# A change to a kernel

A Trainium2 kernel in raw Bass. Each change is traced through the code before it is run; then its result is given, and at the end why.

## The inputs

From the reference program:

~~~python
D_MODEL = 1024
BATCH = 1
SEQ = 128
DEPTH = 2
DEC_BATCH = 1
DEC_SEQ = 1024
PAST_LEN = 128
GRID_W = 64
GROUP_W = 256
D_MIX = 4 * GROUP_W
HEAD_DIM = 64
A_HEADS = 4
CHUNK = 128
C_Q_HEADS = 4
C_KV_HEADS = 2
C_GROUPS = C_Q_HEADS // C_KV_HEADS
WINDOW = 128
QBLK = 128
D_HEADS = 4
WIN_R = 8
WIN_C = 16
CONV_W = 3
ROPE_BASE = 10000.0
EPS = 1e-6
NEG = -1e30
SPLIT_SIZES = (GROUP_W, GROUP_W, GROUP_W,
               GROUP_W, GROUP_W, GROUP_W, GROUP_W,
               C_Q_HEADS * HEAD_DIM, C_KV_HEADS * HEAD_DIM, C_KV_HEADS * HEAD_DIM, GROUP_W,
               D_HEADS * HEAD_DIM, D_HEADS * HEAD_DIM, D_HEADS * HEAD_DIM, GROUP_W)
D_IN = 7 * GROUP_W + (C_Q_HEADS + 2 * C_KV_HEADS) * HEAD_DIM + GROUP_W + 3 * D_HEADS * HEAD_DIM + GROUP_W
kernel_name = 'hybrid_diffusion_denoise_step'
_drawn_inputs = setup_inputs
def setup_inputs(seed: int = 0) -> dict:
    key = jax.random.key(seed)
    ks = jax.random.split(key, 20)
    nrm = jax.random.normal
    f32 = jnp.float32
    return {
        'x_prompt': nrm(ks[0], (BATCH, SEQ, D_MODEL), f32),
        'x_sample': nrm(ks[1], (DEC_BATCH, DEC_SEQ, D_MODEL), f32),
        'cache_c_k': nrm(ks[2], (DEC_BATCH, DEPTH, PAST_LEN, C_KV_HEADS, HEAD_DIM), f32),
        'cache_c_v': nrm(ks[3], (DEC_BATCH, DEPTH, PAST_LEN, C_KV_HEADS, HEAD_DIM), f32),
        'cache_d_k': nrm(ks[4], (DEC_BATCH, DEPTH, PAST_LEN, D_HEADS, HEAD_DIM), f32),
        'cache_d_v': nrm(ks[5], (DEC_BATCH, DEPTH, PAST_LEN, D_HEADS, HEAD_DIM), f32),
        'c': nrm(ks[6], (DEC_BATCH, D_MODEL), f32),
        'c_ctx': nrm(ks[7], (D_MODEL,), f32),
        'norm_g': 1.0 + 0.02 * nrm(ks[8], (DEPTH, D_MODEL), f32),
        'w_mod': 0.5 * D_MODEL ** -0.5 * nrm(ks[9], (DEPTH, D_MODEL, 3 * D_MODEL), f32),
        'b_mod': 0.02 * nrm(ks[10], (DEPTH, 3 * D_MODEL), f32),
        'w_in': D_MODEL ** -0.5 * nrm(ks[11], (DEPTH, D_MODEL, D_IN), f32),
        'w_out': D_MIX ** -0.5 * nrm(ks[12], (DEPTH, D_MIX, D_MODEL), f32),
        'w_s': CHUNK ** -0.5 * nrm(ks[13], (DEPTH, A_HEADS, CHUNK, CHUNK), f32),
        'b_s': 1.0 + 0.02 * nrm(ks[14], (DEPTH, A_HEADS, CHUNK), f32),
        'w_conv': CONV_W ** -0.5 * nrm(ks[15], (DEPTH, CONV_W, GROUP_W), f32),
        'sink': 0.5 * nrm(ks[16], (DEPTH, C_Q_HEADS), f32),
        'rpb': 0.1 * nrm(ks[17], (DEPTH, D_HEADS, 2 * WIN_R - 1, 2 * WIN_C - 1), f32),
        'final_g': 1.0 + 0.02 * nrm(ks[18], (D_MODEL,), f32),
    }
def setup_inputs(seed=0):
    import zlib
    import numpy as np
    out = dict(_drawn_inputs(seed))
    spreads = {}
    factors = {'cache_c_k': 8.0,
     'cache_c_v': 7.693,
     'cache_d_k': 6.697,
     'cache_d_v': 5.416,
     'norm_g': 2.882,
     'b_s': 8.0,
     'sink': 64.0,
     'rpb': 64.0,
     'final_g': 2.874}
    for name, (base, spread) in spreads.items():
        noise = np.random.default_rng([zlib.crc32(name.encode()), seed]).standard_normal(out[name].shape)
        drawn = base * np.exp(spread * noise) if base else spread * noise
        out[name] = __import__('jax').numpy.asarray(drawn.astype(out[name].dtype))
    for name, factor in factors.items():
        out[name] = (out[name] * factor).astype(out[name].dtype)
    return out
~~~

## The kernel

This version passes the check below. Parts that the changes do not touch are left out, as marked.

~~~python
from collections import namedtuple
from contextlib import ExitStack
import numpy as np
import concourse.bass as bass
from concourse import mybir
F32 = mybir.dt.float32
F32R = mybir.dt.float32r
I32 = mybir.dt.int32
ALU = mybir.AluOpType
ACT = mybir.ActivationFunctionType
AX_X = mybir.AxisListType.X
P = 128
D_MODEL = 1024
DEPTH = 2
SEQ = 128
DEC_SEQ = 1024
T = DEC_SEQ + SEQ
KT = D_MODEL // P
CH = 384
NCH = T // CH
TT = T // P
# ... lines 22 to 37 left out
NO = {x: n for n, x in enumerate(TILES)}
N_TILES = N_IN + KT
STEPS = [(n, c) for c in range(NCH) for n in range(2)] + [(n, c) for n in range(2, N_IN) for c in range(NCH)]
OUT_STEPS = [(f, c) for f in range(KT) for c in range(2)] + [(f, 2) for f in range(KT)]
# ... lines 42 to 74 left out
def build(nc, xT, cond, w_mod, w_mod0, b_mod, norm_g, final_g, w_tiles, w_sT, b_s, w_conv, sink, rpb,
          cckT, ccv, cdkT, cdv, ident_c, rope_c, band_c, row_c, col_c, yT, sckT, scvT, sdkT, sdvT):
    with ExitStack() as ctx:
        def sb(name, shape, dt=F32):
            return ctx.enter_context(nc.sbuf_tensor(name, shape, dt))
        def sem(name):
            return ctx.enter_context(nc.semaphore(name))
# ... lines 82 to 84 left out
        xy = sb("xy", [P, KT, T])
        slots = sb("slots", [P, 11, T])
# ... lines 87 to 99 left out
        ones = sb("ones", [P, P])
        silu = sb("silu", [P, KT, 2])
        fin_g = sb("fin_g", [P, KT])
# ... lines 103 to 106 left out
        psum = ctx.enter_context(nc.psum_tensor("psum", [P, 8, 512], F32))
        qC, kC, qD, kD = (lambda t: slots[:, t]), slots[:, 2], (lambda t: slots[:, 4 + t]), (lambda t: slots[:, 6 + t])
        vC = slots[:, 3].rearrange("p (t d) -> p t d", t=TT)
        vA = slots[:, 8:10].rearrange("p a n -> p (a n)").rearrange("p (t d) -> p t d", t=TT)
        def vD(t):
            at = slots[:, 0:2] if t else slots[:, 8:10]
# ... lines 113 to 123 left out
        swapped = slots[:, 9, 0:DEC_SEQ]
        x_new = slots[:, 0:2]
        BANK_A = 6
        LAT, CTX = slice(0, DEC_SEQ), slice(DEC_SEQ, T)
        def chunks(ap):
            return ap.rearrange("p (c n) -> p c n", c=NCH)
        diag = slots[:, 8].rearrange("p (t n) -> p t n", t=TT)
        RSTD_BANK = 3
        def norm_sums(tiles):
            for t in tiles:
                last = nc.tensor.matmul(psum[:, BANK_A, t:t + 1], squares[:, t * P:(t + 1) * P], ones[:, 0:1],
                                        start=True, stop=True)
            return last
        def rsqrt(own, settle, out, v, s0, s1):
            own(nc.vector.tensor_scalar(s0.bitcast(I32), v.bitcast(I32), 1, None, ALU.arith_shift_right))
            settle()
            own(nc.vector.tensor_scalar(out.bitcast(I32), s0.bitcast(I32), -1, RSQRT_MAGIC, ALU.mult, ALU.add))
            settle()
            for _ in range(3):
                own(nc.vector.scalar_tensor_tensor(s0, out, -0.5, out, ALU.mult, ALU.mult))
                settle()
                own(nc.vector.tensor_tensor(s1, s0, v, ALU.mult))
                settle()
                own(nc.vector.scalar_tensor_tensor(out, s1, 1.5, out, ALU.add, ALU.mult))
                settle()
        def norm_rsqrt(own, settle, lo, hi):
            ms, rstd = small[:, 0, lo:hi], small[:, 1, lo:hi]
            own(nc.vector.tensor_scalar(ms, psum[:, BANK_A, lo:hi], 1.0 / D_MODEL, EPS, ALU.mult, ALU.add))
            settle()
            rsqrt(own, settle, rstd, ms, small[:, 2, lo:hi], small[:, 3, lo:hi])
        consts_in = sem("consts_in")
        x_in = [sem(f"x_in{k}") for k in range(KT)]
        masks_in = sem("masks_in")
        mod_taken = sem("mod_taken")
        pro_half = sem("pro_half")
        wmod_in = [sem(f"wmod_in{i}") for i in range(3)]
        cond_tanh = sem("cond_tanh")
        cond_ready = sem("cond_ready")
        wmod_used = sem("wmod_used")
        modrow_ready = sem("modrow_ready")
        modT_ready = sem("modT_ready")
        x_squared = sem("x_squared")
        squares_added = sem("squares_added")
        pro_step = sem("pro_step")
        pro_norm = [sem("pro_" + x) for x in ("diag_ready", "rstd_ready")]
        pro_ones, pro_sums = sem("pro_ones"), sem("pro_sums")
        CONSTS = 4
        pro_copied = sem("pro_copied")
# ... lines 172 to 176 left out
        each = ["scaled", "h_hi_ready", "h_lo_ready",
# ... lines 178 to 182 left out
                "y_hi_ready", "y_lo_ready", "x_chunk", "x_saved", "x_sq", "sq_added",
                "sums_ready", "diag_ready", "rstd_ready"]
        Signals = namedtuple("Signals", both + each)
        for_both = [sem(n) for n in both]
        signals = [Signals(*for_both, *[sem(f"{n}_{layer}") for n in each]) for layer in range(DEPTH)]
# ... lines 188 to 197 left out
        def load_weights(sp, layer, w):
            s = signals[layer]
            loaded = (s.w_loaded0, s.w_loaded1, s.w_loaded2, s.w_loaded3)[raw_at(w)]
            sp.dma_start(RAW[raw_at(w)], w_tiles[layer, w if w < N_TILES else w - KT]).then_inc(loaded, 16)
        def high_half(act, layer, w, halves=(0, 1)):
            s = signals[layer]
            loaded = (s.w_loaded0, s.w_loaded1, s.w_loaded2, s.w_loaded3)[raw_at(w)]
            act.wait_ge(loaded, 16 * loads_until(layer, w))
            for a, b in [w_halves(w)[i] for i in halves]:
                nc.scalar.copy(w_hi[:, w % 2, a:b], RAW[raw_at(w)][:, a:b]).then_inc(s.hi_ready, 1)
        def low_half(pool, layer, w):
            s = signals[layer]
            for i, (a, b) in enumerate(w_halves(w)):
# ... lines 211 to 213 left out
        def pieces(c):
            if c < NCH - 1:
                return [(slice(c * CH, (c + 1) * CH), 0)]
            return [(slice(c * CH, DEC_SEQ), 0), (CTX, 1)]
        def cols_of(c):
            return slice(c * CH, (c + 1) * CH)
# ... lines 220 to 270 left out
        LAST = DEPTH - 1
        mod_rows = (xy[:, 0, 0:D_MODEL], xy[:, 1, 0:D_MODEL])
        mod_part = (xy[:, 2, 0:D_MODEL], xy[:, 3, 0:D_MODEL])
        mod_row = (xy[:, 2, D_MODEL:T], xy[:, 3, D_MODEL:T])
# ... lines 275 to 277 left out
        def mod_at(layer, g):
            if g not in (MOD_AT[KT:2 * KT] if layer == LAST else MOD_AT):
                return None
            return 3 * KT + MOD_AT.index(g) - KT if layer == LAST else MOD_AT.index(g)
        def of_third(layer, g, table):
            if g not in table or (layer == LAST and table[g][0] != 1):
                return None
            return (3 if layer == LAST else table[g][0]), table[g][1]
        def sum_at(layer, g):
            return of_third(layer, g, SUM_AT)
        def turn_mod_at(layer, g):
            return of_third(layer, g, TURN_MOD_AT)
        S_AT = ({12 + 2 * j: (2 * j, 2 * j + 1) for j in range(9)}
                | {30 + 2 * j: (18 + 2 * j, 19 + 2 * j) for j in range(4)} | {38: (26,)}
                | {42 + 2 * j: (27 + 2 * j, 28 + 2 * j) for j in range(4)} | {50: (35,)})
        V_AT = {s + 2: pairs for s, pairs in S_AT.items()}
        S_STEP = {p: s for s, pairs in S_AT.items() for p in pairs}
        def units_of(pairs):
            return [2 * p + r for p in pairs for r in range(2)]
        def unit_bank(u):
            return BANK_S + u % PROBS
        def values_at(p):
            return slice(p % 2 * P, p % 2 * P + P)
        CV_AT = {7 + q: q for q in range(3)}
        DV_AT = {25 + j: (0, j) for j in range(6)} | {37 + j: (1, j) for j in range(6)}
        AV_AT = {46 + q: q for q in range(6)}
        MIX_AT = {56 + q: q for q in range(6)}
        ROPE_AT = {6: 0, 9: 1, 15: 2}
        ROPED = (slots[:, 2, LAT], slots[:, 0, LAT], slots[:, 1, LAT])
        ROPE_TILE = (NO["ck", 0], NO["cq", 0], NO["cq", 1])
        tanh_slot = {("cz", 0): 8, ("cz", 1): 8, ("dz", 0): 5, ("dz", 1): 3, ("az", 0): 2, ("az", 1): 2,
                     ("bz", 0): 10, ("bz", 1): 10}
        raw_slot = {("ck", 0): 2, ("cq", 0): 0, ("cq", 1): 1, ("dk", 0): 6, ("dk", 1): 7, ("dq", 0): 4, ("dq", 1): 5,
                    ("av", 0): 3, ("av", 1): 10, ("bc", 0): 2, ("bc", 1): 4, ("cv", 0): 10}
        conv_slot = (3, 6)
        dv_pair = ((10, 0), (10, 2))
        def v_group(t, q):
            return slots[:, dv_pair[t][q // 2], (q % 2) * 512:(q % 2) * 512 + 512]
        def v_source(t, n):
            if n == V_CTX:
                return slots[:, dv_pair[t][0], CTX]
            return v_group(t, n // N_BLK)[:, (n % N_BLK) * P:(n % N_BLK + 1) * P]
        V_GROUPS = [range(3 * j, min(3 * j + 3, V_CTX + 1)) for j in range(6)]
        Y_ORDER = [4, 5, 6, 7, 2, 3, 0, 1]
        DONE = {at: g + 1 for g, at in enumerate(STEPS)}
        N_STEPS = OUT_0 + len(OUT_STEPS)
        ENDS = ([DONE[n, NCH - 1] - 1 for n in range(N_IN)] + [OUT_0 + 2 * f + 1 for f in range(KT)]
                + [OUT_0 + 2 * KT + f for f in range(KT)])
# ... lines 326 to 331 stand in the diff
        def rstd_at(c):
            return psum[:, SPREAD[c], 0:CH]
        def scaled_at(c, k):
            banks = SCALED[c == 2]
            return psum[:, banks[(KT * c + k) % len(banks)], 0:CH]
        def part_of(c, cols):
            return slice(cols.start - c * CH, cols.stop - c * CH)
        def squares_in(st):
            return sum(f > 0 for f, _ in OUT_STEPS[:st + 1])
        def square_at(f, c):
            return slots[:, 9 + f % 2, cols_of(c)]
        def read_count(n):
            return 1 if n == 0 else n
        def part_read(s, eng, n, c=NCH - 1):
            eng.wait_ge((s.free0, s.free1, s.free2)[c], read_count(n))
        stage = slots[:, :, :].rearrange("p a n -> p (a n)")
        MOD_W = 2 * D_MODEL
        wmod_sb = stage[:, 0:3 * MOD_W].rearrange("p (b n) -> p b n", b=3)
        modrow = flat_prob[:, T:T + 768].rearrange("p (b n) -> p b n", b=3)
        vectors = stage[:, 3 * MOD_W:6 * T]
        silu_c = vectors[:, 0:KT * 32].rearrange("p (k m) -> p k m", k=KT)
        cond_sb = vectors[:, 256:256 + 2 * KT].rearrange("p (k c) -> p k c", c=2)
        tanh_c = vectors[:, 272:272 + 2 * KT].rearrange("p (k c) -> p k c", c=2)
        bmod_sb = vectors[:, 288:288 + 24 * DEPTH].rearrange("p (l n) -> p l n", l=DEPTH)
        square_of = lambda k: slots[:, 10 if k % 2 else 7]
        first_rstd = slots[:, 6]
        first_scaled = (slots[:, 9], slots[:, 10])
        AHEAD = 3
        HALVES = ([(slice(0, 2 * CH), 0)], pieces(NCH - 1))
        ROW_BANK, TURN_BANK, SUM_BANK = 6, 7, 0
        def first_parts(k):
            return [pieces(c) for c in range(NCH)] if k == 0 else HALVES
        def first_count(k, i):
            return sum(len(first_parts(j)) for j in range(k)) + i + 1
        def sync_start(sp):
            sp.dma_start(cond_sb, cond).then_inc(consts_in, 16)
            sp.dma_start(ident[:, :], ident_c).then_inc(consts_in, 16)
            sp.dma_start(bmod_sb, b_mod).then_inc(consts_in, 16)
            sp.dma_start(layer_g[:, :, :], norm_g).then_inc(consts_in, 16)
            for k in range(KT):
                sp.dma_start(xy[:, k], xT[k]).then_inc(x_in[k], 16)
            for k in range(KT):
                if k >= 3:
                    sp.wait_ge(wmod_used, k - 2)
                sp.dma_start(wmod_sb[:, k % 3], w_mod0[k]).then_inc(wmod_in[k % 3], 16)
# ... lines 377 to 380 left out
            sp.dma_start(fin_g[:, :], final_g).then_inc(masks_in, 16)
        def pool_start(pool):
            low_half(pool, 0, 0)
            pool.wait_ge(pro_norm[0], TT)
            low_half(pool, 0, 1)
            pool.wait_ge(masks_in, 16 * 3)
        def scalar_start(act):
            def copy_row(k):
# ... lines 389 to 391 left out
                nc.scalar.copy(modrow[:, k % AHEAD], psum[:, ROW_BANK, 0:2 * P]).then_inc(modrow_ready, 1)
            def make_high(k, i):
                act.wait_ge(signals[0].scaled, first_count(k, i))
# ... lines 395 to 397 left out
                last.then_inc(signals[0].h_hi_ready, 1)
            act.wait_ge(consts_in, 16 * CONSTS)
            nc.scalar.activation(tanh_c, cond_sb, ACT.Tanh, scale=0.5).then_inc(cond_tanh, 1)
            for k in range(KT):
# ... lines 402 to 404 left out
                nc.scalar.activation(square_of(k) if k else squares, xy[:, k], ACT.Square).then_inc(x_squared, 1)
# ... lines 406 to 410 left out
            def copy_rstd(c):
                act.wait_ge(pro_norm[1], 3 * (c + 1))
                nc.scalar.copy(first_rstd[:, cols_of(c)], psum[:, RSTD_BANK + c, 0:CH]).then_inc(pro_copied, 1)
# ... lines 414 to 425 left out
        def tensor_start(pe):
            s = signals[0]
# ... lines 428 to 445 left out
            def spread(c):
                for t in range(3 * c, 3 * c + 3):
                    pe.wait_ge(pro_norm[0], t + 1)
                    nc.tensor.matmul(psum[:, RSTD_BANK + c, (t % 3) * P:(t % 3 + 1) * P], ones[:, :], diag[:, t],
                                     start=True, stop=True).then_inc(pro_norm[1], 1)
            def project(k, c):
# ... lines 452 to 455 left out
                for n in range(2):
# ... lines 457 to 460 left out
                    for w, h in ((w_hi, h_hi), (w_hi, h_lo), (w_lo, h_hi)):
                        last = nc.tensor.matmul(psum[:, 3 * n + c, 0:CH], w[:, n, k, :], h[:, k, cols_of(c)],
# ... lines 463 to 466 left out
                    if (k, c, n) == (KT // 2 - 1, NCH - 1, 1):
                        last.then_inc(pro_half, 1)
            def sums(c):
                pe.wait_ge(squares_added, KT - 2 + c + 1)
                for t in range(3 * c, 3 * c + 3):
                    nc.tensor.matmul(psum[:, SUM_BANK, t:t + 1], squares[:, t * P:(t + 1) * P], ones[:, 0:1],
# ... lines 473 to 484 left out
            for c in range(NCH):
# ... lines 486 to 494 left out
        def vector_start(dve):
            s = signals[0]
# ... lines 497 to 502 left out
            def take_mods(k):
# ... lines 504 to 512 left out
                own(nc.vector.tensor_scalar(mods[:, 0, KT + k], mods[:, 0, KT + k], 1.0, layer_g[:, 0, k:k + 1],
                                            ALU.add, ALU.mult))
                settle()
            def make_scaled(k, i):
                if k >= 2:
                    dve.wait_ge(s.h_lo_ready, first_count(k - 2, len(first_parts(k - 2)) - 1))
                for cols, cnd in first_parts(k)[i]:
                    last = nc.vector.scalar_tensor_tensor(first_scaled[k % 2][:, cols], xy[:, k, cols],
                                                          mods[:, 0, KT + k, cnd:cnd + 1], first_rstd[:, cols],
                                                          ALU.mult, ALU.mult)
# ... lines 523 to 531 left out
            nc.vector.memset(ones[:, :], 1.0).then_inc(pro_ones, 1)
            dve.wait_ge(cond_tanh, 1)
            settle()
            own(nc.vector.scalar_tensor_tensor(tanh_c, tanh_c, 1.0, cond_sb, ALU.add, ALU.mult))
            settle()
            nc.vector.tensor_scalar(silu_c[:, :, 0:2], tanh_c, 0.5, None, ALU.mult).then_inc(cond_ready, 1)
            own(nc.vector.tensor_scalar(silu[:, :, :], tanh_c, 0.5, None, ALU.mult))
# ... lines 539 to 548 left out
            for c in range(NCH):
                nc.vector.tensor_tensor(squares[:, cols_of(c)], squares[:, cols_of(c)], square_of(KT - 1)[:, cols_of(c)],
                                        ALU.add).then_inc(squares_added, 1)
            take_mods(0)
            dve.wait_ge(pro_sums, TT)
            ms, rstd = small[:, 0, 0:TT], small[:, 1, 0:TT]
            own(nc.vector.tensor_scalar(ms, psum[:, SUM_BANK, 0:TT], 1.0 / D_MODEL, EPS, ALU.mult, ALU.add))
            settle()
            rsqrt(own, settle, rstd, ms, small[:, 2, 0:TT], small[:, 3, 0:TT])
            for t in range(TT):
                nc.vector.tensor_scalar(diag[:, t], ident[:, :], rstd[:, t:t + 1], None, ALU.mult
# ... lines 560 to 572 left out
        def sync_layer(sp, layer):
            s = signals[layer]
# ... lines 575 to 586 left out
            def load_vectors(to):
                sp.dma_start(conv_w[:, :, :], w_conv[to]).then_inc(signals[to].layer_in, 16)
                sp.dma_start(sinks[:, :], sink[to]).then_inc(signals[to].layer_in, 16)
                sp.dma_start(ck_c[:, :], cckT[to]).then_inc(signals[to].layer_in, 16)
                sp.dma_start(cv_c[:, :], ccv[to]).then_inc(signals[to].layer_in, 16)
                sp.dma_start(ck_d[:, :, :], cdkT[to]).then_inc(signals[to].layer_in, 16)
            def load_rope(to):
                sp.dma_start(flat_table[:, 0:2 * DEC_SEQ], rope_c).then_inc(signals[to].rope_in, 16)
            def load_x(f, part):
                cols = slice(0, 2 * CH) if part == 0 else cols_of(2)
# ... lines 597 to 613 left out
            for g in range(OUT_0):
# ... lines 615 to 619 left out
                if g == 5:
                    sp.wait_ge(s.chunk_done, 5)
                    sp.dma_start(vD(0)[:, V_CACHE], cdv[layer, :, 0, :]).then_inc(s.cache0_in, 16)
                    if layer > 0:
                        sp.wait_ge(signals[layer - 1].x_saved, 16 * 2 * KT)
# ... lines 625 to 652 left out
            for st, (f, c) in enumerate(OUT_STEPS):
                g = OUT_0 + st
                load_ring(g)
                if layer < LAST and st == 2:
                    sp.wait_ge(s.bc_used, 2)
                    load_vectors(layer + 1)
                if layer < LAST and st in (19, 20):
                    sp.wait_ge(s.lo_ready, halves_until(layer, N_W - 3 + st - 19))
                    load_weights(sp, layer + 1, st - 19)
                if layer < LAST and st == 22:
                    sp.wait_ge(s.lo_ready, halves_until(layer, N_W))
                    load_rope(layer + 1)
                if c > 0:
# ... lines 666 to 668 left out
                    if layer < LAST:
                        cols = slice(0, 2 * CH) if c == 1 else cols_of(2)
                        sp.dma_start(x_kept[:, f, cols], xy[:, f, cols]).then_inc(s.x_saved, 16)
        def pool_layer(pool, layer, step):
            s = signals[layer]
# ... lines 674 to 688 left out
            for g in range(N_STEPS):
# ... lines 690 to 692 left out
                if g in ROPE_AT:
# ... lines 694 to 697 left out
                    nc.gpsimd.tensor_tensor(ROPED[j], ROPED[j], cos_t, ALU.mult).then_inc(s.cos_ready, 1)
# ... lines 699 to 706 left out
                if layer < LAST and g >= N_STEPS - 2:
                    low_half(pool, layer + 1, g - (N_STEPS - 2))
        def scalar_layer(act, layer):
            s = signals[layer]
            def make_high(to, c, k):
                act.wait_ge(signals[to].scaled, KT * c + k + 1)
# ... lines 713 to 715 left out
                last.then_inc(signals[to].h_hi_ready, 1)
            def copy_part(n, c):
# ... lines 718 to 722 left out
                cols = cols_of(c)
                if part == "dv":
# ... lines 725 to 732 left out
                    rows = (CH if c < NCH - 1 else DEC_SEQ - c * CH) // GRID_W
                    first = c * CH // GRID_W
                    src = psum[:, bank, 0:rows * GRID_W].rearrange("p (r c) -> p r c", c=GRID_W)
                    for q in range(N_CG):
                        col = d_keys(q)[1]
                        to = v_group(t, q)[:, first * KC:(first + rows) * KC]
                        last = nc.scalar.copy(to.rearrange("p (r c) -> p r c", c=KC), src[:, :, col:col + KC])
                    if c == NCH - 1:
                        last = nc.scalar.copy(slots[:, dv_pair[t][0], CTX], psum[:, bank, CH - P:CH])
                    last.then_inc(signal, 1)
                    if c == NCH - 1:
                        part_read(s, act, n)
                        act.dma_start(sdvT[layer, t], slots[:, dv_pair[t][0], CTX]).then_inc(s.v_out, 16)
                    return
                dst = slots[:, raw_slot[part, t]]
# ... lines 748 to 762 left out
                if part == "dq":
                    for lo, hi in ((0, 6), (6, 8), (8, 12), (12, 16)):
                        if lo * GRID_W // CH != c:
                            continue
                        rg = lo // QR
                        src = psum[:, bank, lo * GRID_W - c * CH:hi * GRID_W - c * CH]
# ... lines 769 to 772 left out
                    if c == NCH - 1:
                        last = nc.scalar.mul(dst[:, CTX], psum[:, bank, CH - P:CH], scale)
                    last.then_inc(signal, 1)
                    return
                nc.scalar.mul(dst[:, cols], psum[:, bank, 0:CH], scale).then_inc(signal, 1)
                if c == NCH - 1 and part in ("ck", "cv", "dk"):
                    if n == 1:
                        act.wait_ge(s.cv_in, NCH)
# ... lines 781 to 784 left out
            def tanh_part(n, c):
# ... lines 786 to 801 left out
                nc.scalar.activation(slots[:, tanh_slot[part, t], cols_of(c)], psum[:, c, 0:CH], ACT.Tanh, scale=0.5
# ... lines 803 to 812 left out
            def copy_probs(u):
                n = BLOCKS[u]
                act.wait_ge(s.turned, u + 1)
                nc.scalar.copy(prob[:, u % PROBS, 0:n * P], psum[:, unit_bank(u), 0:n * P]).then_inc(s.copied, 1)
            def natural(g):
                if g in CV_AT:
                    q = CV_AT[g]
                    act.wait_ge(s.cv_turned, q + 1)
                    if q == 0:
                        act.wait_ge(s.chunk_done, DONE[0, NCH - 1])
                    nc.scalar.copy(vC[:, 3 * q:3 * q + 3, :], psum[:, BANK_O, MISC].rearrange("p (t d) -> p t d", t=3)
                                   ).then_inc(s.cv_natural, 1)
                if g in DV_AT:
# ... lines 826 to 834 left out
                    nc.scalar.copy(vD(t)[:, blocks[0]:blocks[0] + w, :],
                                   psum[:, BANK_O, P:P + w * P].rearrange("p (b d) -> p b d", d=P)
                                   ).then_inc(s.dv_natural, 1)
                if g in AV_AT:
# ... lines 839 to 842 left out
                    nc.scalar.copy(vA[:, 3 * (q % 3):3 * (q % 3) + 3, P * (q // 3):P * (q // 3) + P],
                                   psum[:, BANK_O, MISC].rearrange("p (t d) -> p t d", t=3)).then_inc(s.av_natural, 1)
            def y_high(c):
                act.wait_ge(s.chunk_done, OUT_0 - 3 + c + 1)
                for k in Y_ORDER:
# ... lines 848 to 853 left out
                    nc.scalar.copy(h_hi[:, k, cols_of(c)], xy[:, k, cols_of(c)]).then_inc(s.y_hi_ready, 1)
# ... lines 855 to 857 left out
            for g, (n, c) in enumerate(STEPS):
# ... lines 859 to 874 left out
            for st, (f, c) in enumerate(OUT_STEPS):
# ... lines 876 to 880 left out
                if layer < LAST and st == len(OUT_STEPS) - 2:
# ... lines 882 to 885 left out
                if f >= 3:
                    act.wait_ge(s.sq_added, squares_in(st) - (4 if c < 2 else 2))
                act.wait_ge(s.x_chunk, st + 1)
                dst = squares[:, cols_of(c)] if f == 0 else square_at(f, c)
                nc.scalar.activation(dst, xy[:, f, cols_of(c)], ACT.Square).then_inc(s.x_sq, 1)
                if layer < LAST:
                    if st == len(OUT_STEPS) - 1:
                        high_half(act, layer + 1, 1)
                    for at in range(*MAKE_AT[st]) if st in MAKE_AT else ():
                        make_high(layer + 1, at // KT, at % KT)
                if layer == LAST:
                    for at in range(*MAKE_AT[st - 1]) if st - 1 in MAKE_AT else ():
                        act.wait_ge(y_scaled, at + 1)
                        act.dma_start(yT[at % KT, :, cols_of(at // KT)], slots[:, 3 + at % KT, cols_of(at // KT)]
                                      ).then_inc(y_out, 16)
        def tensor_layer(pe, layer):
            s = signals[layer]
            def products(w, k, cols, bank, order):
                for a, h in ((w_hi, h_hi), (w_hi, h_lo), (w_lo, h_hi)):
                    last = nc.tensor.matmul(psum[:, bank, 0:CH], a[:, w % 2, k, :], h[:, k, cols],
# ... lines 906 to 934 left out
            def turn_rows(sources, signal):
                for b, src in enumerate(sources):
# ... lines 937 to 948 left out
            def mod_sums(j, c):
                for q in range(4):
                    last = nc.tensor.matmul(psum[32 * q:32 * q + 32, BANK_O, P:P + 256], ones[:, 0:32],
# ... lines 952 to 978 left out
            def misc(g):
# ... lines 980 to 987 left out
                if g in CV_AT:
                    q = CV_AT[g]
                    pe.wait_ge(s.cv_in, NCH)
                    turn_rows([slots[:, 10, t * P:(t + 1) * P] for t in range(3 * q, 3 * q + 3)], s.cv_turned)
# ... lines 992 to 997 left out
                if g in DV_AT:
                    t, j = DV_AT[g]
                    if j == 0:
                        for b in range(NCH):
                            part_read(s, pe, NO["dv", t], b)
                    turn_rows([v_source(t, b) for b in V_GROUPS[j]], s.dv_turned)
                if g in AV_AT:
                    q = AV_AT[g]
                    part_read(s, pe, NO["av", q // 3], q % 3)
                    src = slots[:, raw_slot["av", q // 3]]
# ... lines 1008 to 1014 left out
            def sum_tokens(at, lo, hi, adds):
                pe.wait_ge(at.sq_added, adds)
                norm_sums(range(lo, hi)).then_inc(at.sums_ready, 1)
            def sum_last(at):
                pe.wait_ge(at.sq_added, squares_in(len(OUT_STEPS) - 2))
                pe.wait_ge(at.x_sq, len(OUT_STEPS))
                for t in range(6, TT):
                    tokens = slice(t * P, (t + 1) * P)
                    nc.tensor.matmul(psum[:, BANK_A, t:t + 1], squares[:, tokens], ones[:, 0:1], start=True, stop=False)
                    last = nc.tensor.matmul(psum[:, BANK_A, t:t + 1], slots[:, 9 + (KT - 1) % 2, tokens], ones[:, 0:1],
                                            start=False, stop=True)
                last.then_inc(at.sums_ready, 1)
            def spread_tokens(at, lo, hi):
                for t in range(lo, hi):
                    pe.wait_ge(at.diag_ready, t + 1)
                    nc.tensor.matmul(psum[:, SPREAD[t // 3], (t % 3) * P:(t % 3 + 1) * P], ones[:, :],
                                     diag_of(t), start=True, stop=True).then_inc(at.rstd_ready, 1)
            order = range(KT)
            for g, (n, c) in enumerate(STEPS):
                if layer == 0 and n < 2:
                    continue
                if n == 0 and layer > 0:
                    pe.wait_ge(signals[layer - 1].x_chunk, len(OUT_STEPS) - 2 + c)
# ... lines 1038 to 1042 left out
                for at, k in enumerate(order):
                    if at < len(turned_here):
                        turn_probs(turned_here[at])
                    if at == 4:
                        misc(g)
                        if layer > 0 and g == 0:
                            pe.wait_ge(s.h_lo_ready, KT * 2)
                            sum_last(signals[layer - 1])
                    if at == 5 and layer > 0 and g == 1:
                        spread_tokens(signals[layer - 1], 6, TT)
# ... lines 1053 to 1056 left out
                    last = products(n, k, cols_of(c), (3 if n == 1 else 0) + c, order)
# ... lines 1058 to 1065 left out
                        pe.wait_ge(s.cache0_in, 16 * (layer + 1))
                        pe.wait_ge(s.dv_natural, 6)
                    if first == 3 * GROUP_P:
                        pe.wait_ge(s.cache1_in, 16 * (layer + 1))
                        pe.wait_ge(s.dv_natural, 12)
                    pe.wait_ge(s.copied, 2 * last + 2)
                    if first > 0:
                        pe.wait_ge(s.gated, first)
                    for p in V_AT[g]:
                        values(p)
                if g in S_AT:
                    first, last = S_AT[g][0], S_AT[g][-1]
                    if first == 0:
                        pe.wait_ge(s.layer_in, 16 * LAYER_IN * (layer + 1))
                        pe.wait_ge(s.rope_ready, 2)
                    if first <= GROUP_P <= last:
                        pe.wait_ge(s.rope_ready, 3)
                    if first == 2 * GROUP_P:
                        part_read(s, pe, NO["dk", 0])
                        for b in range(NCH):
                            part_read(s, pe, NO["dq", 0], b)
                    if first == 3 * GROUP_P:
                        part_read(s, pe, NO["dk", 1])
                        for b in range(NCH):
                            part_read(s, pe, NO["dq", 1], b)
                    for p in S_AT[g]:
                        scores(p)
            order = Y_ORDER
            for st, (f, c) in enumerate(OUT_STEPS):
                w = OUT_W[st]
                if st < 3:
                    pe.wait_ge((s.free0, s.free1, s.free2)[st], N_IN - 1)
                else:
                    pe.wait_ge(s.x_chunk, st - 2)
                for at, k in enumerate(order):
                    if at == 6 and st == 16:
                        sum_tokens(s, 0, 6, squares_in(15))
                    if at == 7 and st == 17:
                        spread_tokens(s, 0, 6)
                    if at % 4 == 0:
                        pe.wait_ge(s.lo_ready, halves_until(layer, w) + at // 4 + 1)
                    if f == 0:
                        pe.wait_ge(s.y_lo_ready, KT * c + at + 1)
                    last = products(w, k, cols_of(c), st % 3, order)
                last.then_inc(s.chunk_done, 1)
# ... lines 1111 to 1116 stand in the diff
                ins.then_inc(signal, 1)
                told[signal.name] = told.get(signal.name, 0) + 1
                pending[signal.name] = (signal, told[signal.name])
            def settle():
                for signal, count in pending.values():
                    dve.wait_ge(signal, count)
                pending.clear()
            def make_scaled(to, c, k):
                banks = len(SCALED[c == 2])
                if KT * c + k >= banks:
                    dve.wait_ge(signals[to].h_lo_ready, KT * c + k - banks + 1)
                for cols, cnd in pieces(c):
                    at = part_of(c, cols)
                    last = nc.vector.scalar_tensor_tensor(scaled_at(c, k)[:, at], xy[:, k, cols],
                                                          mods[:, to, KT + k, cnd:cnd + 1], rstd_at(c)[:, at],
                                                          ALU.mult, ALU.mult)
                tell(last, signals[to].scaled)
            def make_low(to, c, k):
                dve.wait_ge(signals[to].h_hi_ready, KT * c + k + 1)
                for cols, cnd in pieces(c):
                    last = nc.vector.scalar_tensor_tensor(h_lo[:, k, cols], scaled_at(c, k)[:, part_of(c, cols)],
                                                          mods[:, to, k, cnd:cnd + 1], h_hi[:, k, cols],
                                                          ALU.add, ALU.subtract)
                last.then_inc(signals[to].h_lo_ready, 1)
            def make_rstd(at, lo, hi):
                dve.wait_ge(at.sums_ready, 1 if lo == 0 else 2)
                norm_rsqrt(tell, settle, lo, hi)
                for t in range(lo, hi):
                    nc.vector.tensor_scalar(diag_of(t), ident[:, :], small[:, 1, t:t + 1], None, ALU.mult
                                            ).then_inc(at.diag_ready, 1)
            def y_of(part, t):
                return xy[:, 2 * "abcd".index(part[0]) + t]
            def multiply(g):
                k = g % KT
                if k == 0 and g > 0:
                    dve.wait_ge(s.mod_sum, 2 * (g // KT))
                dve.wait_ge((s.mod_in0, s.mod_in1)[g % 2], 16 * (g // 2 + 1))
                settle()
                for cnd in range(2):
                    if k == 0:
                        ins = nc.vector.tensor_scalar(mod_part[cnd], mod_rows[g % 2], silu[:, k, cnd:cnd + 1],
                                                      None, ALU.mult)
                    else:
                        ins = nc.vector.scalar_tensor_tensor(mod_part[cnd], mod_rows[g % 2],
                                                             silu[:, k, cnd:cnd + 1], mod_part[cnd],
                                                             ALU.mult, ALU.add)
                    tell(ins, s.mod_used if cnd else s.dve_step)
            def mods_at(g):
# ... lines 1165 to 1171 left out
                if turn_mod_at(layer, g):
# ... lines 1173 to 1179 left out
                    if j == 2:
                        settle()
                        tell(nc.vector.scalar_tensor_tensor(dst, dst, 1.0, layer_g[:, 1], ALU.add, ALU.mult))
            def rope(j):
                raw = ROPED[j]
                for c in range(NCH):
                    part_read(s, dve, ROPE_TILE[j], c)
                if j == 0:
                    dve.wait_ge(s.rope_in, 16 * (layer + 1))
                    dve.wait_ge(s.chunk_done, DONE[0, NCH - 1])
# ... lines 1190 to 1192 left out
                tell(nc.vector.tensor_tensor(swapped, swapped, sin_t, ALU.mult))
# ... lines 1194 to 1197 left out
            def take_part(n, c):
# ... lines 1199 to 1201 left out
                cols = cols_of(c)
                y, src = y_of(part, t)[:, cols], psum[:, c, 0:CH]
                freed = (s.free0, s.free1, s.free2)[c]
                settle()
                if part[1] == "z":
                    if n_tanh[0] == 0 and layer > 0:
                        dve.wait_ge(signals[layer - 1].x_saved, 16 * 2 * KT)
# ... lines 1209 to 1211 left out
                    tell(nc.vector.scalar_tensor_tensor(y, slots[:, tanh_slot[part, t], cols], 1.0, src,
                                                        ALU.add, ALU.mult), freed)
# ... lines 1214 to 1216 left out
                if part == "bh":
                    part_read(s, dve, NO["bc", t], c)
                    x = slots[:, raw_slot["bc", t], cols]
                    tell(nc.vector.tensor_tensor(x, src, x, ALU.mult), freed)
                    if c == NCH - 1:
                        convolve(t)
                    return
                tell(nc.vector.scalar_tensor_tensor(y, src, 0.5, y, ALU.mult, ALU.mult), freed)
                if part == "bb" and c == NCH - 1:
                    settle()
                    tell(nc.vector.tensor_tensor(y_of(part, t), y_of(part, t), slots[:, conv_slot[t]], ALU.mult),
                         s.bc_used)
            def convolve(t):
                x, to = slots[:, raw_slot["bc", t]], slots[:, conv_slot[t]]
# ... lines 1231 to 1237 left out
                tell(nc.vector.tensor_scalar(to, x, conv_w[:, t, 1:2], None, ALU.mult))
                settle()
                for a, b in ((0, DEC_SEQ), (DEC_SEQ, T)):
                    tell(nc.vector.scalar_tensor_tensor(to[:, a + 1:b], x[:, a:b - 1], conv_w[:, t, 0:1],
                                                        to[:, a + 1:b], ALU.mult, ALU.add))
                settle()
                for a, b in ((0, DEC_SEQ), (DEC_SEQ, T)):
                    tell(nc.vector.scalar_tensor_tensor(to[:, a:b - 1], x[:, a + 1:b], conv_w[:, t, 2:3],
                                                        to[:, a:b - 1], ALU.mult, ALU.add))
            ss, rs = small[:, 4, :], small[:, 5, :]
            squared = slots[:, 4]
            def normalise(stage_):
                settle()
                if stage_ < 2:
# ... lines 1252 to 1254 left out
                    sq = squared.rearrange("p (t d) -> p t d", t=TT)
                    vj = vA[:, :, j * P:(j + 1) * P]
                    tell(nc.vector.tensor_tensor(sq, vj, vj, ALU.mult))
                    settle()
                    tell(nc.vector.tensor_reduce(
                        ss.rearrange("p (t h) -> p t h", t=TT)[:, :, 2 * j:2 * j + 2],
                        squared.rearrange("p (t h d) -> p t h d", t=TT, h=2), AX_X, ALU.add))
                elif stage_ == 2:
                    tell(nc.vector.tensor_scalar(ss, ss, 1.0 / HEAD_DIM, EPS, ALU.mult, ALU.add))
                    settle()
                    rsqrt(tell, settle, rs, ss, small[:, 6, :], small[:, 7, :])
                else:
                    flat = vA[:, :, :].rearrange("p t (h d) -> p (t h) d", h=4)
                    tell(nc.vector.tensor_tensor(
                        flat, flat, rs.rearrange("p (n o) -> p n o", o=1).broadcast_to([P, 36, HEAD_DIM]),
                        ALU.mult), s.av_normal)
            def read_mix(q):
# ... lines 1272 to 1276 left out
                tmp = slots[:, 4, (q % 2) * CH:(q % 2 + 1) * CH].rearrange("p (t n) -> p t n", t=3)
# ... lines 1278 to 1281 left out
                yq = xy[:, j, c * CH:(c + 1) * CH].rearrange("p (t n) -> p t n", t=3)
                tell(nc.vector.tensor_tensor(yq, yq, tmp, ALU.mult), s.ya_ready)
# ... lines 1284 to 1307 left out
            def norm_unit(u):
# ... lines 1309 to 1313 left out
                nc.vector.tensor_scalar(row, row, stat[:, u % 4, 2:3], None, ALU.mult).then_inc(s.normed, 1)
            def gate_pair(pair):
                mixer, i, t, _ = UNITS[2 * pair]
                settle()
                y, out = xy[:, (4 if mixer == "C" else 6) + t], psum[:, BANK_O, values_at(pair)]
# ... lines 1319 to 1324 left out
                nc.vector.scalar_tensor_tensor(y, out, 0.5, y, ALU.mult, ALU.mult).then_inc(s.gated, 1)
            def y_low(c):
                for at, k in enumerate(Y_ORDER):
# ... lines 1328 to 1330 left out
                    nc.vector.tensor_tensor(h_lo[:, k, cols_of(c)], xy[:, k, cols_of(c)], h_hi[:, k, cols_of(c)],
                                            ALU.subtract).then_inc(s.y_lo_ready, 1)
            settle()
            if layer > 0:
                before = signals[layer - 1]
                make_rstd(before, 6, TT)
                dve.wait_ge(before.rstd_ready, TT)
# ... lines 1338 to 1343 left out
            for g, (n, c) in enumerate(STEPS):
# ... lines 1345 to 1349 left out
                if g in S_AT:
                    if S_AT[g][0] == 0:
                        dve.wait_ge(s.layer_in, 16 * LAYER_IN * (layer + 1))
                        settle()
                        tell(nc.vector.tensor_scalar(sinks[:, :], sinks[:, :], -1.0, None, ALU.mult))
# ... lines 1355 to 1366 left out
                mods_at(g + 1)
                if g + 1 in MIX_AT:
                    read_mix(MIX_AT[g + 1])
                if g >= OUT_0 - 3:
                    y_low(g - (OUT_0 - 3))
            def add_squares(st):
                f, c = OUT_STEPS[st]
                if f == 0:
                    return
                cols = cols_of(c)
                dve.wait_ge(s.x_sq, st + 1)
                dve.wait_ge(s.sq_added, squares_in(st) - 1)
                nc.vector.tensor_tensor(squares[:, cols], squares[:, cols], square_at(f, c), ALU.add
                                        ).then_inc(s.sq_added, 1)
            for st, (f, c) in enumerate(OUT_STEPS):
                g = OUT_0 + st
                if c < 2:
                    dve.wait_ge((s.x_loaded0, s.x_loaded1)[f % 2], 16 * (f // 2 + 1 + KT // 2 * layer))
                else:
                    dve.wait_ge((s.x_loaded2, s.x_loaded3)[f % 2], 16 * (f // 2 + 1 + KT // 2 * layer))
                dve.wait_ge(s.chunk_done, g + 1)
                settle()
                for cols, cnd in pieces(c):
                    at = slice(cols.start - c * CH, cols.stop - c * CH)
                    last = nc.vector.scalar_tensor_tensor(xy[:, f, cols], psum[:, st % 3, at],
                                                          mods[:, layer, 2 * KT + f, cnd:cnd + 1], x_new[:, f % 2, cols],
                                                          ALU.mult, ALU.add)
                tell(last, s.x_chunk)
                if st not in (0, 16):
                    add_squares(st - 1)
                if st == 15:
                    add_squares(st)
                    make_rstd(s, 0, 6)
                if st in MAKE_AT:
                    settle()
                    for at in range(*MAKE_AT[st]):
                        tc, tk = divmod(at, KT)
                        if layer < LAST:
                            if tk == 0:
                                dve.wait_ge(s.rstd_ready, 3 * (tc + 1))
                            make_scaled(layer + 1, tc, tk)
                            if at > 0:
                                make_low(layer + 1, *divmod(at - 1, KT))
                        else:
                            if tk == 0:
                                dve.wait_ge(s.rstd_ready, 3 * (tc + 1))
# ... lines 1413 to 1422 stand in the diff
                                           psum[:, SPREAD[c], 0:CH], ALU.mult, ALU.mult).then_inc(y_scaled, 1)
        def diag_of(t):
            at = T + (t if t < 6 else t - 6) * P
# ... lines 1426 to 1439 stand in the diff
                sp.wait_ge(y_out, 16 * 3 * KT)
            @block.gpsimd
            def _(pool):
                step = [0]
# ... lines 1444 to 1454 stand in the diff
                for layer in range(DEPTH):
                    tensor_layer(pe, layer)
            @block.vector
            def _(dve):
                told, pending = {}, {}
                vector_start(dve)
                for layer in range(DEPTH):
                    vector_layer(dve, layer, told, pending)
def constants():
    f = np.float32
    ident = np.eye(P, dtype=f)
    half = HEAD_DIM // 4
    freqs = f(ROPE_BASE) ** (-np.arange(half, dtype=f) / f(half))
    t = np.arange(DEC_SEQ)
    d = np.arange(P) % HEAD_DIM
    pos = np.where(d[:, None] < HEAD_DIM // 2, (t // GRID_W)[None, :], (t % GRID_W)[None, :]).astype(f)
    ang = (pos * freqs[d % half][:, None]).astype(f)
    sign = np.where(d % (2 * half) < half, f(-1), f(1))[:, None]
    rope = np.concatenate([np.cos(ang), sign * np.sin(ang)], axis=1).astype(f)
    q, k = np.arange(P)[:, None], np.arange(P)[None, :]
    zero = np.zeros((P, P), f)
    band = np.concatenate([np.where(k >= q, f(0), f(-NEG)), zero, zero, np.where(k <= q, f(0), f(-NEG))],
                          axis=1).astype(f)
    row, col = np.arange(P) // QC, np.arange(P) % QC
    row_masks, col_masks = [], []
    for rg in range(2):
        key, query = d_keys(rg * N_CG)[0] + np.arange(KR)[None, :], (rg * QR + row)[:, None]
        start = np.clip(query - WIN_R // 2, 0, ROWS - WIN_R)
        row_masks.append(np.where((key >= start) & (key < start + WIN_R), f(0), f(-NEG)))
    for cg in range(N_CG):
        key, query = d_keys(cg)[1] + np.arange(KC)[None, :], (cg * QC + col)[:, None]
        start = np.clip(query - WIN_C // 2, 0, GRID_W - WIN_C)
        if cg == BIAS_CLASS.index(BIAS_CLASS[cg]):
            col_masks.append(np.where((key >= start) & (key < start + WIN_C), f(0), f(-NEG)))
    return ident, rope, band, np.stack(row_masks, axis=1).astype(f), np.stack(col_masks, axis=1).astype(f)
def rpb_tables(rpb):
    padded = np.pad(rpb, ((0, 0), (0, 0), (WIN_R, WIN_R), (2 * WIN_C, 2 * WIN_C)))
    row, col = np.arange(P)[:, None, None] // QC, np.arange(P)[:, None, None] % QC
    tables = []
    for t in range(2):
        for rg in range(2):
            for cls in range(N_CLASS):
                cg = BIAS_CLASS.index(cls)
                first_row, first_col = d_keys(rg * N_CG + cg)
                dr = first_row + np.arange(KR)[None, :, None] - (rg * QR + row) + WIN_R - 1 + WIN_R
# ... lines 1500 to 1557 left out
~~~

## The check

Each version is built for the chip and then run in the instruction-level simulator with its race detector on. The run must end, and the outputs must be finite and agree with the reference within bounds. A version can fail by a data race, a semaphore race, a deadlock, NaN or inf, wrong values, a read of memory that it has not written, or a refusal by the build. The simulator fills memory that was never written with NaN and refuses most reads of bytes that still belong to an earlier tile.

## Change 1, to the kernel above

~~~diff
--- before.py
+++ after.py
@@ -326,6 +326,7 @@
         HIGH_AT = {w: ENDS[w - 2] for w in range(2, N_W)}
         OUT_W = [N_IN + f + (KT if c == 2 else 0) for f, c in OUT_STEPS]
         N_SPLIT = 2 * KT
+        POOL_OUT = 2
         MAKE_AT = {17: (0, 3), 18: (3, 6), 19: (6, 9), 20: (9, 12), 21: (12, 15), 22: (15, 16)}
         SPREAD = (5, 7, 6)
         SCALED = ((3, 4, 6), (5, 7))
@@ -1111,6 +1112,9 @@
             if layer == LAST:
                 sum_last(s)
                 spread_tokens(s, 6, TT)
+                for t in range(6, TT):
+                    nc.tensor.matmul(psum[:, RSTD_BANK, (t % 3) * P:(t % 3 + 1) * P], ones[:, :], diag_of(t),
+                                     start=True, stop=True).then_inc(rstd_again, 1)
         def vector_layer(dve, layer, told, pending):
             s = signals[layer]
             def tell(ins, signal=s.dve_step):
@@ -1413,10 +1417,14 @@
                             make_out(tc, tk)
                     if layer < LAST and st == max(MAKE_AT):
                         make_low(layer + 1, 1, KT - 1)
+                    if layer == LAST and st == max(MAKE_AT):
+                        for k in range(POOL_OUT):
+                            nc.vector.tensor_scalar(slots[:, 3 + k, cols_of(2)], xy[:, k, cols_of(2)],
+                                                    fin_g[:, k:k + 1], None, ALU.mult).then_inc(y_gained, 1)
             if layer == LAST:
                 make_rstd(s, 6, TT)
                 dve.wait_ge(s.rstd_ready, TT)
-                for k in range(KT):
+                for k in range(POOL_OUT, KT):
                     make_out(2, k)
         def make_out(c, k):
             nc.vector.scalar_tensor_tensor(slots[:, 3 + k, cols_of(c)], xy[:, k, cols_of(c)], fin_g[:, k:k + 1],
@@ -1426,14 +1434,20 @@
             return flat_prob[:, at:at + P]
         y_scaled = sem("y_scaled")
         y_out = sem("y_out")
+        y_gained, rstd_again = sem("y_gained"), sem("rstd_again")
+        rstd_copied, y_pooled = sem("rstd_copied"), sem("y_pooled")
+        last_rstd = slots[:, 2, cols_of(2)]
         with nc.Block() as block:
             @block.sync
             def _(sp):
                 sync_start(sp)
                 for layer in range(DEPTH):
                     sync_layer(sp, layer)
-                for k in range(KT):
-                    sp.wait_ge(y_scaled, N_SPLIT + k + 1)
+                for at, k in enumerate([2, 3, 4, 0, 5, 6, 1, 7]):
+                    if k < POOL_OUT:
+                        sp.wait_ge(y_pooled, k + 1)
+                    else:
+                        sp.wait_ge(y_scaled, N_SPLIT + k - POOL_OUT + 1)
                     sp.dma_start(yT[k, :, cols_of(2)], slots[:, 3 + k, cols_of(2)]).then_inc(y_out, 16)
                 for out in (signals[LAST].c_out, signals[LAST].v_out, signals[LAST].k_out):
                     sp.wait_ge(out, 32 * DEPTH)
@@ -1444,11 +1458,18 @@
                 pool_start(pool)
                 for layer in range(DEPTH):
                     pool_layer(pool, layer, step)
+                pool.wait_ge(y_gained, POOL_OUT)
+                pool.wait_ge(rstd_copied, 1)
+                for k in range(POOL_OUT):
+                    y = slots[:, 3 + k, cols_of(2)]
+                    nc.gpsimd.tensor_tensor(y, y, last_rstd, ALU.mult).then_inc(y_pooled, 1)
             @block.scalar
             def _(act):
                 scalar_start(act)
                 for layer in range(DEPTH):
                     scalar_layer(act, layer)
+                act.wait_ge(rstd_again, NCH)
+                nc.scalar.copy(last_rstd, psum[:, RSTD_BANK, 0:CH]).then_inc(rstd_copied, 1)
             @block.tensor
             def _(pe):
                 tensor_start(pe)
~~~

### Trace

1. The diff, hunk by hunk.
- Hunk 1 adds `POOL_OUT = 2`.
- Hunk 2 adds three matmuls into `psum[:, RSTD_BANK]` (bank 3, columns 0:384) on the last layer, from `ones` and `diag_of(6..8)`, with increments of `rstd_again`.
- Hunk 3 adds two Vector `tensor_scalar` writes at st 22 into slots 3 and 4, columns 768:1152, with `y_gained`. It also shortens the final `make_out(2, k)` loop to k = 2..7.
- Hunk 4 adds four semaphores and `last_rstd = slots[:, 2, 768:1152]`, and reorders the final SP stores with new waits.
- Hunk 5 adds two GpSimd multiplies over slots 3 and 4, with `y_pooled`.
- Its ACT part copies bank 3 into `last_rstd`, with `rstd_copied`.

2. Names. `RSTD_BANK = 3` is defined in `build`. `y_gained`, `rstd_again`, `rstd_copied`, `y_pooled` and `last_rstd` are assigned before `nc.Block()`, and the engine functions run inside it, as with `y_scaled`. Nothing is read before assignment. Semaphores grow by four. The full count has left-out parts. SBUF and PSUM allocations do not grow.

3. PE operands. Is `diag_of(t)` ready for the extra matmuls? `spread_tokens(s, 6, TT)` comes just before on the same queue and waits `at.diag_ready, t + 1` for t = 6, 7, 8, so diag_ready has reached 9. `diag_of` gives flat_prob offsets T, T+128 and T+256 for these tokens. The same region held tokens 0..2, which `make_rstd(s, 6, TT)` overwrites by existing code. No later printed line writes it. `ones` is fp32 [128,128], the diagonal is [128,128], and each output is 128 columns at 0, 128 or 256, within one bank. Every matmul has `start=True, stop=True`. Each clears has_written bits in bank 3, but none accumulates, so finished data stays: the Trainium skill's PSUM page says only bits are cleared.

4. Does anything else use bank 3 at that moment? Output steps write `st % 3`, banks 0..2. `SPREAD` is (5, 7, 6) and sums use `BANK_A`, 6. `SCALED` contains bank 3, but `make_scaled` for the next layer runs only under `layer < LAST`. Its layer 0 use of bank 3 precedes layer 1, whose projection n = 1 already writes banks 3..5. Within layer 1, probability copies may read bank 3 (`unit_bank`; `BANK_S` is left out). PE waits `s.copied, 2 * last + 2` before values, and for the last pairs that wait comes before the output steps. Vector reads of scores precede `turned`, which precedes the copy. The PE writes are therefore ordered after them.

5. ACT copy. `act.wait_ge(rstd_again, NCH)` waits for 3, and there are exactly three increments from t = 6, 7, 8. Each is attached to its matmul, so all 384 columns have been written. ACT reads bank 3 while Vector may be reading bank 6 in `make_out(2, k)`: different banks, hence no collision. PE has no further instruction. PSUM to SBUF in fp32 is a legal ACT copy.

6. Is slot 2, columns 768:1152, free? Its users are `kC`/raw `ck`, tanh of `az`, raw `bc` 0, the rope tile, the raw `dv` 1 groups (`dv_pair`) and, in the prologue, `wmod_sb`. The output phase uses slots 0:2 (`x_new`), 3..10 (`3 + k`) and 9/10 (`square_at`). Slot 2 lies in none of them. Its earlier PE readers are on the queue before rstd_again. Vector readers in `take_part` and `convolve` use `tell` and later `settle()`, and the diagonals counted in diag_ready come after many settles. The ck export DMA reads slot 2 early; slot 2 is rewritten by later tiles before this point, but the guard of that reuse is in left-out lines of `copy_part` and `tanh_part`. The new write comes later than that reuse, so it leans on the same completed guard rather than adding an unguarded overlap.

7. Vector additions at st 22. `max(MAKE_AT)` is 22, where f = 6, c = 2. The operands `xy[:, 0, cols_of(2)]` and `xy[:, 1, cols_of(2)]` were written at st 16 and 17 with `tell(last, s.x_chunk)`. The `settle()` under `if st in MAKE_AT` waits for st 22's own pending count too, so no stale same-engine read remains. Later steps write only f = 7. `fin_g` has a [P,1] slice and is already read by `make_out` from st 17, where the skipped-over wait, if any, stood earlier than these reads.

8. Are slots 3 and 4, columns 768:1152, safe at st 22 instead of after the sums? ACT's yT stores cover `at` 0..15, so at // KT is 0 or 1 and columns 0:768. Squares use slots 9 and 10. Slot 3 last served `conv_slot[0]` or `av`, and slot 4 served `squared`, `tmp` or `bc` 1. These are Vector uses under settle, PE reads that complete before `chunk_done` of st 22, on which Vector waits, or ACT's writes of raw `av` 0 and `bc` 1, which PE and Vector waited for before they used those tiles. The `tmp` of `read_mix` spans only 0:768. Disjoint or ordered.

9. GpSimd. `pool.wait_ge(y_gained, POOL_OUT)` needs 2, and st 22 gives two increments from k = 0, 1. `rstd_copied` needs 1 and gets one. Each `tensor_tensor(y, y, last_rstd, ALU.mult)` has all operands in SBUF, fp32, [128, 384], so no PSUM rule is broken. The in-place form reads and writes the same elements. The two multiplies touch different slots, and neither reads what the other wrote, so the skill's GPSIMD warning about cores running ahead into the next instruction does not bite. Both SBUF inputs start at partition 0, as do Vector's.

10. SP counts. `y_scaled` first reaches `N_SPLIT` = 16 from the loop (MAKE_AT covers 0..15). Then k = 2 makes 17, k = 3 makes 18, up to k = 7 at 22. The wait is 16 + k − 2 + 1: k = 2 gives 17, k = 5 gives 20, k = 7 gives 22. These match. k = 0 waits `y_pooled` 1 and k = 1 waits 2, each incremented by its own multiply on one FIFO engine. The list [2, 3, 4, 0, 5, 6, 1, 7] holds each k once, so y_out still gets 8 + 16 stores, which is 16 * 24 = `16 * 3 * KT`. Each semaphore has a single incrementing engine, apart from y_out, whose users are unchanged.

11. Can it deadlock? PE needs diag_ready from Vector's `make_rstd(s, 6, TT)`, which needs sums from PE's `sum_last`. That in turn needs `x_sq` 24 from ACT and squares_in(22) adds from Vector. ACT's new wait stands after all its layer work, including the yT issues that wait on y_scaled up to 16. Pool's waits stand after `pool_layer`, and no Vector wait refers to Pool's new work. The chain Vector → PE → ACT → Pool → SP has no back edge.

12. Values. k = 0, 1 become (x · fin_g) · rstd, the same product as `make_out`, whose printed part takes `xy`, `fin_g` and the SPREAD bank. ones.T @ diag places each token's rstd in its column on every partition: bank 3 column 0 is token tile 6, which is column 768, aligned with `cols_of(2)`. Only rounding may differ.

13. Weighing. No fault was met. The riskiest new access is ACT's write of slot 2 read by GpSimd, closed by `act.wait_ge(rstd_again, NCH)` and `pool.wait_ge(rstd_copied, 1)`. What remains uncertain is an unseen user of slot 2 or bank 3 in left-out lines. The forecast is a pass.

Verdict before the run: it passes the check (chance of passing: 90 in 100).

### Result

The version passed the check. It also gave the right result on a Trainium2 chip.

## Why change 1 passed

A near version failed with a data race:

~~~text
RaceCondition: Single-core race (core 0)
WRITE(slots) without proper synchronization with prior op WRITE(slots) which is DVE instruction #1412, but this WRITE is only synchronized with DVE instructions through #1407.
Prior Instruction I-13933 : DVE TensorScalarPtr out=[dt.float32@slots_set+11136:[[12672, 128], [1, 384]]] in=[dt.float32@xy_set+7680:[[9216, 128], [1, 384]], dt.float32@fin_g_set+6:[[8, 128], [1, 1]], dt.float32@psum_set+3072:[[4096, 128], [1, 384]]] op0=AluOpType.mult reverse0=False op1=AluOpType.mult reverse1=False apply_transpose=False is_tensor_scalar_addr=False is_scalar_tensor_tensor=True is_tensor_tensor_scan=False negate_second_output=False  update:S[y_scaled]++1
[cut]
~~~

From that version to this one:

~~~diff
--- before.py
+++ after.py
@@ -1437,5 +1437,5 @@
         y_gained, rstd_again = sem("y_gained"), sem("rstd_again")
         rstd_copied, y_pooled = sem("rstd_copied"), sem("y_pooled")
-        last_rstd = slots[:, 9, cols_of(2)]
+        last_rstd = slots[:, 2, cols_of(2)]
         with nc.Block() as block:
             @block.sync
@@ -1470,5 +1470,4 @@
                     scalar_layer(act, layer)
                 act.wait_ge(rstd_again, NCH)
-                act.wait_ge(signals[LAST].sq_added, squares_in(len(OUT_STEPS) - 2))
                 nc.scalar.copy(last_rstd, psum[:, RSTD_BANK, 0:CH]).then_inc(rstd_copied, 1)
             @block.tensor
~~~

The easiest place to break was the home of the copied rstd row. ACT writes `last_rstd` after only `act.wait_ge(rstd_again, NCH)`. That wait orders ACT behind the extra matmuls, and so behind the Vector writes of the diagonals. It does not cover the `make_out(2, k)` calls that follow them. Those fill `slots[:, 3 + k, cols_of(2)]` for k = 2..7, slots 5 to 10. GpSimd's two results take slots 3 and 4. `last_rstd = slots[:, 2, cols_of(2)]` lies outside both.

The near version used slot 9, which is `make_out(2, 6)`'s output. The message names exactly that write: `slots_set+11136` is 9 · 1152 + 768, `fin_g_set+6` is k = 6, and `psum_set+3072` is bank 6. ACT was synchronized through Vector #1407, and the prior write is #1412. #1407 is likely the last diagonal, with k = 2..6 the five instructions after it. The removed wait on `squares_in(len(OUT_STEPS) - 2)`, 20 adds, covered earlier square additions, not this output. The rule comes from the message: a write must be synchronized with another engine's prior write to the same bytes.

The trace in hindsight. The forecast was right. Step 6 decided it: the output phase uses slots 0:2 and 3..10, so "Slot 2 lies in none of them". Step 5 and step 10 held on recount: three `rstd_again` increments, `y_scaled` waits from 17 to 22, 24 stores counted by `y_out`. Step 13 credits the two waits, which do order the copy and GpSimd's read, but the choice of slot is what keeps ACT clear of the Vector outputs. Steps 4 and 6 leaned on left-out lines (`BANK_S`, the guards of slot 2's reuse), and step 7 on a wait for `fin_g` that it did not trace. The simulator pass settles those doubts for the checker, and the chip run gave the right result.

To carry over. When a change moves work to other engines and parks an intermediate in a reused buffer, compare its slot and columns with every earlier read and write that its waits do not cover. Count which instruction its waits reach.
